# A change to a kernel

A Trainium2 kernel in raw Bass. Each change is traced through the code before it is run; then its result is given, and at the end why.

## The inputs

From the reference program:

~~~python
D_MODEL = 1024
BATCH = 1
SEQ = 512
DEPTH = 1
CHUNK = 64
EPS = 1e-6
A_HEADS = 8
A_KV_HEADS = 2
A_HEAD_DIM = 64
A_GROUP = A_HEADS // A_KV_HEADS
A_WINDOW = 128
A_WINDOW_CHUNKS = A_WINDOW // CHUNK
REL_BUCKETS = 32
REL_MAX_DIST = 128
B_HEADS = 4
B_KEY_DIM = 128
B_VAL_DIM = 128
B_CONV = 4
B_CONV_CH = 2 * B_HEADS * B_KEY_DIM + B_HEADS * B_VAL_DIM
MEM_LEN = 256
X_HEADS = 4
X_HEAD_DIM = 128
N_GROUPS = 4
EXPERTS_PER_GROUP = 8
N_EXPERTS = N_GROUPS * EXPERTS_PER_GROUP
TOP_K_IN_GROUP = 2
D_EXPERT = 256
IN_SIZES = (A_HEADS * A_HEAD_DIM, A_KV_HEADS * A_HEAD_DIM, A_KV_HEADS * A_HEAD_DIM,
            B_HEADS * B_KEY_DIM, B_HEADS * B_KEY_DIM, B_HEADS * B_VAL_DIM, B_HEADS * B_VAL_DIM,
            B_HEADS, B_HEADS, D_MODEL, D_MODEL)
IN_COLS = sum(IN_SIZES)
kernel_name = "hybrid_swa_gdn_hmoe_block"
~~~

The reference program's inputs, by name, type and shape:

~~~text
x: float32 [1, 512, 1024]
mem: float32 [1, 256, 1024]
rel_bias_table: float32 [32, 8]
norm_mix_g: float32 [1, 1024]
w_in: float32 [1, 1024, 4872]
a_sink: float32 [1, 8]
b_conv_w: float32 [1, 4, 1536]
b_A_log: float32 [1, 4]
b_dt_bias: float32 [1, 4]
b_norm_g: float32 [1, 128]
w_up_a: float32 [1, 512, 1024]
w_up_b: float32 [1, 512, 1024]
w_out: float32 [1, 1024, 1024]
norm_x_g: float32 [1, 1024]
norm_mem_g: float32 [1, 1024]
w_cq: float32 [1, 1024, 512]
w_ck: float32 [1, 1024, 512]
w_cv: float32 [1, 1024, 512]
w_co: float32 [1, 512, 1024]
norm_ffn_g: float32 [1, 1024]
w_group_router: float32 [1, 1024, 4]
b_group_router: float32 [1, 4]
w_expert_router: float32 [1, 1024, 32]
b_expert_router: float32 [1, 32]
w_exp_gate: float32 [1, 32, 1024, 256]
w_exp_up: float32 [1, 32, 1024, 256]
w_exp_down: float32 [1, 32, 256, 1024]
norm_final_g: float32 [1024]
~~~

## The kernel

This version passes the check below. Parts that the changes do not touch are left out, as marked.

~~~python
import itertools
from contextlib import ExitStack
import numpy as np
import concourse.bass as bass
from concourse import mybir
F32 = mybir.dt.float32
F32R = mybir.dt.float32r
I32 = mybir.dt.int32
ALU = mybir.AluOpType
ACT = mybir.ActivationFunctionType
AX = mybir.AxisListType.X
P = 128
T = 512
NT = T // P
D = 1024
KD = D // P
EPS = 1e-6
A_HEADS, A_DIM, WIN = 8, 64, 64
A_KEYS = 3 * WIN
BIAS_W = 192
B_HEADS = 4
X_HEADS = 4
MEM = 256
NM = MEM // P
BUCKETS = 32
EXPERTS, GROUPS, PER_GROUP, FE = 32, 4, 8, 256
CAP = 64
ROUNDS = T // CAP
ROUND_SLOTS = CAP * EXPERTS
SLOTS = T * EXPERTS
PAD_DEST = 1 << 20
PAD = 4096
U32 = mybir.dt.uint32
RT_SLOT = KD * 36 + 36
LEVELS = [1, 2, 4, 8, 16, 32, 64]
BANKS = 8
TURN = 32
RING = 3
CHUNK_W = 2048
UNROLL = 6
EW = 2 * KD * FE + 2 * D
TURNS, REST = divmod(EXPERTS, UNROLL)
DEEP = 3
LAG = 4
BIG = 1e30
C_AQ, C_AK, C_BQ, C_BZ, C_AB, C_GA, C_GB = 0, 512, 768, 2304, 2816, 2824, 3848
K_ID, K_INCL, K_STRICT, K_ONES, K_M1T, K_LEVEL = 0, 1, 2, 3, 4, 5
K_COLS = (K_LEVEL + len(LEVELS)) * P
K_IOTA = K_COLS
K_GIOTA = K_IOTA + EXPERTS
K_BUCKET = K_GIOTA + GROUPS
K_SUM = K_BUCKET + BIAS_W
K_SLOT = K_SUM + 8
K_DEST = K_SLOT + CAP
K_HALF = K_DEST + 2 * NT
K_ALL = K_HALF + 1
# ... lines 57 to 85 left out
def pieces_after(job):
    k = job[0]
    if k in ("tA", "tk", "tAT", "tv"):
        return 1
    if k in ("P", "PX") and job[1] % 2:
        return 1 if job[2] < 5 else 2
    return 2 if k in ("u", "S") or job == ("w", 1) else 0
# ... lines 93 to 103 left out
    def chunk_pair(a, b):
        out = []
        for kind in ("G", "kk", "qk", "tA", "tk", "tAT", "tv"):
            out += [(kind, a), (kind, b)]
        for n in range(1, len(LEVELS)):
            out += [("P", a, n), ("P", b, n)]
            for c in (a, b):
                out.append(("PX", c, n))
        out += [("w", c) for c in (a, b) if c]
        for c in (a, b):
            out += [("u", c)] + [("o1", c)] * (c > 0) + [("S", c)] * (c < NT - 1) + [("o2", c)]
        return out
# ... lines 116 to 119 left out
        for _ in range(pieces_after(job)):
# ... lines 121 to 129 left out
    for half in range(2):
# ... lines 131 to 147 left out
SOFTMAX_AT = {("gb", 1): 0, ("sc", 2, 0): 1, ("sc", 3, 0): 2, ("gb", 5): 3}
ON_ACT = {"o2", "tAT", "w", "u", "ty", "ga", "gb", "pt", "pv", "aq", "ak", "av", "cq", "xs", "xp"}
def split(job):
    return job[0] in ("conv", "z", "ak", "aq", "gp", "ga", "gb", "ua", "ub", "wo", "cq", "co")
def low_in_place(c):
    return c[0] in ("ua", "ub") or c == ("wo", 0) or (c[0] == "w_in" and (c[1] < C_BQ or c[1] >= C_GA))
def emptied_by(job):
    if job[0] == "gp":
        return None
    return "act" if job[0] in ON_ACT or job[:2] == ("hT", "ffn") else "dve"
# ... lines 158 to 184 left out
def program(nc, x, mem, rel_bias_table, norm_mix_g, w_in, a_sink, b_conv_w, b_A_log, b_dt_bias, b_norm_g,
# ... lines 186 to 208 left out
    place = {c: n for n, c in enumerate(chunks)}
# ... lines 210 to 221 left out
    def before_part(m):
        return split_chunks[m - 2] if m >= 2 else None
# ... lines 224 to 233 left out
    bias_rows = nc.dram_tensor("bias_rows", (A_HEADS, WIN, BIAS_W), F32, kind="Internal").ap()
    h_rows = nc.dram_tensor("h_rows", (T, D), F32, kind="Internal").ap()
    slot_dest = nc.dram_tensor("slot_dest", (SLOTS, 1), I32, kind="Internal").ap()
    y_half = nc.dram_tensor("y_half", (2 * 2 * T, D // 2), F32, kind="Internal").ap()
    with ExitStack() as ctx:
        def sb(name, shape, dt=F32):
            return ctx.enter_context(nc.sbuf_tensor(name, shape, dt))
        def sem(name):
            return ctx.enter_context(nc.semaphore(name))
        bank = ctx.enter_context(nc.psum_tensor("bank", [P, BANKS, 512], F32))
        xres = sb("xres", [P, NT, D])
        with nc.sbuf_tensor("y_hi", [P, KD, T], F32R) as y_hi:
            pass
        hT = sb("hT", [P, KD, T])
        rows = sb("rows", [P, 2, D])
        with nc.sbuf_tensor("ring_low", [P, RING, CHUNK_W], F32R) as ring_low:
            pass
        ring = sb("ring", [P, RING, CHUNK_W])
        cst = sb("cst", [P, K_SLOT])
        ids = sb("ids", [P, 2 * NT], I32)
        TINY = 984
# ... lines 255 to 257 left out
        with nc.sbuf_tensor("arena", [P, arena_words], F32) as arena:
# ... lines 259 to 264 left out
        def cutter(buf, limit, start=0):
            top = [start] if buf is not tiny else tiny_at
            def cut(words, pattern=None, **kw):
                a = buf[:, top[0]:top[0] + words]
                top[0] += words
                assert top[0] <= limit, top[0]
                return a.rearrange(pattern, **kw) if pattern else a
            return cut
# ... lines 273 to 313 left out
        gain_out = arena[:, arena_words - D:arena_words]
# ... lines 315 to 330 left out
        table = cut(A_HEADS)
        squares, var, rstd, newton = cut(20), cut(32), cut(32), cut(32)
        xstat = tiny[:, tiny_at[0]:tiny_at[0] + 16 * NT]
        th16 = [cut(16) for _ in range(14)]
        (sp_m, sp_n, g_tok, beta, g_cum, g_last, gam, e_last, e_kd, s_bk, s_bgk, s_kd, s_bv, s_q) = th16
        rk16, neg_a, o_scale, one, neg_half = cut(16), cut(B_HEADS), cut(16), cut(1), cut(1)
        ss_qk = cut(32)
        stat2, sums2, o_stat = cut(48, "p (b n) -> p b n", b=2), cut(2 * A_HEADS, "p (b n) -> p b n", b=2), cut(16)
# ... lines 339 to 347 left out
        top_e, sel_e = cut(NT * 8, "p (t n) -> p t n", t=NT), cut(2 * NT, "p (t j) -> p t j", t=NT)
        oh = [cut(128, "p (t e) -> p t e", t=NT) for _ in range(3)]
        before = cut(160, "p (t e) -> p t e", t=NT + 1)
        wgt = [cut(4), cut(4)]
        pos_f = [cut(4), cut(4)]
        slot_f = [cut(4), cut(4)]
        slot_i = [cut(4).bitcast(I32), cut(4).bitcast(I32)]
        most_f, most_i = cut(1), cut(1).bitcast(I32)
        idx_all = cut(EXPERTS).bitcast(I32)
        idx = [cut(1).bitcast(I32) for _ in range(UNROLL)]
        cut = cutter(cst, K_COLS, K_M1T * P)
        at_slot = [cut(NT * CAP, "p (t s) -> p t s", t=NT) for _ in range(2)]
        dest_of = [cut(NT * EXPERTS, "p (t e) -> p t e", t=NT) for _ in range(2)]
        junk_e = cut(EXPERTS)
        y_all = cut(EXPERTS).bitcast(I32)
        y_idx = [cut(1).bitcast(I32) for _ in range(UNROLL)]
        vec_rows = rt[:, 832:832 + P]
        bias_f = rt[:, 640:640 + BIAS_W]
        def const(k):
            return cst[:, k * P:(k + 1) * P]
        ident = const(K_ID)
        def over_heads(m):
            return m.rearrange("p (o l) -> p o l", o=1).to_broadcast([P, B_HEADS, P])
        def per_head(s, c, n=P):
            return s[:, 4 * c:4 * c + 4].rearrange("p (h o) -> p h o", o=1).to_broadcast([P, B_HEADS, n])
        x_in = [sem(f"x_in{t}") for t in range(NT)]
        first_in = sem("first_in")
        small_in, late_in = sem("small_in"), sem("late_in")
        lead_in, lead_hi, diag_ready = sem("lead_in"), sem("lead_hi"), sem("diag_ready")
        mem_in = sem("mem_in")
        gains_in = sem("gains_in")
        chunk_in = [sem(f"chunk_in{i}") for i in range(RING)]
        w_hi, w_lo = sem("w_hi"), sem("w_lo")
# ... lines 381 to 384 left out
        emptied = {"act": sem("emptied_act"), "dve": sem("emptied_dve")}
        squared = sem("squared")
        rstd_ready = sem("rstd_ready")
        rows_ready = sem("rows_ready")
# ... lines 389 to 409 left out
        merged_ready = sem("merged_ready")
        res_ready = sem("res_ready")
        grp_ready, grp_exp = sem("grp_ready"), sem("grp_exp")
        before_ready = sem("before_ready")
        oh_ready, slots_ready = sem("oh_ready"), sem("slots_ready")
        listed, list_ready, idx_ready = sem("listed"), sem("list_ready"), sem("idx_ready")
        w_rt_ready, ffn_rstd, dest_ready = sem("w_rt_ready"), sem("ffn_rstd"), sem("dest_ready")
        w_loaded = [sem(f"w_loaded{b}") for b in range(UNROLL)]
        idx_set, gathering, turning, loading = sem("idx_set"), sem("gathering"), sem("turning"), sem("loading")
        gathered = [sem(f"gathered{b}") for b in range(UNROLL)]
        turned, turned_sb = sem("turned"), sem("turned_sb")
        gu_done, gth_ready, hid_ready = sem("gu_done"), sem("gth_ready"), sem("hid_ready")
        hidT_done, hidT_ready, down_done, y_sb = sem("hidT_done"), sem("hidT_ready"), sem("down_done"), sem("y_sb")
        y_out = [sem(f"y_out{b}") for b in range(DEEP)]
        putting = sem("putting")
        put_set, y_in = sem("put_set"), [sem(f"y_in{t}") for t in range(NT)]
        more_w, more_idx_in, more_idx, more_gathered = sem("more_w"), sem("more_idx_in"), sem("more_idx"), sem("more_gathered")
        more_turned, more_turned_sb, more_gu, more_gth = sem("more_turned"), sem("more_turned_sb"), sem("more_gu"), sem("more_gth")
        more_gated, more_hid, more_hidT, more_hidT_sb = sem("more_gated"), sem("more_hid"), sem("more_hidT"), sem("more_hidT_sb")
        more_down, more_y, more_out = sem("more_down"), sem("more_y"), sem("more_out")
        fin_ready, out_done = sem("fin_ready"), sem("out_done")
        scale_ready, scaled, early_fin = sem("scale_ready"), sem("scaled"), sem("early_fin")
        step = {k: sem("step_" + k) for k in ("act", "dve", "pool")}
        def steps(eng, own):
            counted = {}
            def count(s):
                counted[s.name] = counted.get(s.name, 0) + 1
                return counted[s.name]
            def mark(ins, s=own):
                ins.then_inc(s, 1)
                count(s)
            def after(ins, s=own):
                ins.then_inc(s, 1)
                eng.wait_ge(s, count(s))
            def tell(s):
                eng.sem_inc(s, 1)
                count(s)
            return after, mark, tell, counted
        def job_done(eng, job):
            eng.wait_ge(done, at[job] + 1)
        def job_empty(eng, job):
            eng.wait_ge(emptied[emptied_by(job)], nth[job])
        def chunk(c):
            return ring[:, place[c] % RING, :]
        def chunk_free(eng, c):
            if c in part_of and not low_in_place(c):
                eng.wait_ge(w_lo, part_of[c] + 1)
            else:
                job_done(eng, last_use[c])
        def parts_free(eng, m):
            if before_part(m):
                job_done(eng, last_use[before_part(m)])
        def split_columns(c):
            return slice(0, P) if c == ("w_in", C_AK) else slice(0, 256)
        def high_of_chunk(c):
            return w_high[:, part_of[c] % 2, :]
        def interleaved(c):
            return c[0] == "w_in" and c[1] < C_AK
        def landed(c):
            same = chunks[place[c] % RING:place[c] + 1:RING]
            return 16 * sum(4 if interleaved(one) else 2 for one in same)
        def low_of_chunk(c):
            return ring_low[:, place[c] % RING, :] if low_in_place(c) else w_low[:, part_of[c] % 2, :]
        def by_row(tile):
            return tile.rearrange("p (k c) -> p k c", c=256)
        def bank_of(job):
            return bank[:, bank_index[job], :]
        def columns(tile, n, odd):
            b = LEVELS[n]
            return tile.rearrange("p h (m two b) -> p h m two b", two=2, b=b)[:, :, :, int(odd), :]
        def half_bank(o, n):
            return o[:, 0:B_HEADS * P // 2].rearrange("p (h m b) -> p h m b", h=B_HEADS, b=LEVELS[n])
        def zs_of(job):
            _, n, tp = job
            return zs[:, 2 * tp:2 * tp + 2, 2 * n:2 * n + 2, :].rearrange("p t h d -> p t (h d)")
        def scores_of(t):
            n = A_KEYS if t else P
            return xres_flat[:, A_HEADS * A_KEYS * (t % 2):][:, 0:A_HEADS * n].rearrange("p (h k) -> p h k", h=A_HEADS)
        def per_a_head(t, i, n):
            return stat2[:, t % 2, 8 * i:8 * i + 8].rearrange("p (h o) -> p h o", o=1).to_broadcast([P, A_HEADS, n])
        NORM_TILES = {"mix": 0, "mem": NT, "x": NT + NM}
        HALF = P // 2
        def vector(v):
            return v.rearrange("(k p) -> k p", p=P)
        def everywhere(v, n):
            return v.to_broadcast([P, n])
        first = [
            (cst[:, 0:P], consts[:, 0:P]), (vec_rows[0:KD, :], vector(norm_mix_g[0])),
            (vec_rows[KD:2 * KD, :], vector(norm_x_g[0])), (vec_rows[2 * KD:3 * KD, :], vector(norm_mem_g[0])),
            (vec_rows[3 * KD:3 * KD + 48, :], b_conv_w[0].rearrange("w (i p) -> (w i) p", p=P)),
            (vec_rows[3 * KD + 48:4 * KD + 48, :], vector(norm_ffn_g[0])),
        ]
        small = [
            (cst[:, P:], consts[:, P:K_SLOT]), (rt[:, RT_SLOT:RT_SLOT + CAP + 2 * NT + 1], consts[:, K_SLOT:K_ALL]), (table[0:BUCKETS, :], rel_bias_table),
            (sink, everywhere(a_sink, A_HEADS)), (a_log, everywhere(b_A_log, B_HEADS)),
            (dt_b, everywhere(b_dt_bias, B_HEADS)), (gain_b, everywhere(b_norm_g, P)),
            (w_ab[:, :, 0:8], w_in[0, :, C_AB:C_AB + 8].rearrange("(k p) c -> p k c", p=P)),
        ]
        late = [
            (w_rt[:, :, 0:GROUPS], w_group_router[0].rearrange("(k p) c -> p k c", p=P)),
            (w_rt[:, :, GROUPS:36], w_expert_router[0].rearrange("(k p) c -> p k c", p=P)),
            (b_grp, everywhere(b_group_router, GROUPS)), (b_exp, everywhere(b_expert_router, EXPERTS)),
            (gain_e, norm_ffn_g[0].rearrange("(p k) -> p k", k=KD)),
            (ids[:, :], dest_ids), (slot_dest.rearrange("(p n) o -> p (n o)", p=P), pad_list),
        ]
        FIRST, SMALL, LATE = 16 * len(first), 16 * len(small), 16 * len(late)
        def y_total(b):
            return 16 * len(range(b, EXPERTS, DEEP))
        MORE = (ROUNDS - 1) * EXPERTS
        def rounds(eng):
            with eng.Fori(1, ROUNDS, 1) as r:
                with eng.Fori(0, EXPERTS, 1) as e:
                    yield r, e, r * EXPERTS + e - EXPERTS
        block = ctx.enter_context(nc.Block())
        def chunk_source(c, lo):
            kind, c0 = c
            if kind == "ua":
                return w_up_a[0, 4 * lo:4 * lo + 256, c0:c0 + 512].rearrange("(k p) c -> p k c", p=HALF)
            w, width = {"w_in": (w_in, 256), "ub": (w_up_b, 512), "wo": (w_out, 256), "ck": (w_ck, 256),
                        "cv": (w_cv, 256), "cq": (w_cq, 256), "co": (w_co, 512)}[kind]
            return w[0, :, c0:c0 + width].rearrange("(k p) c -> p k c", p=P)[lo:lo + HALF]
        def expert_parts(b):
            w = arena[:, b * EW:(b + 1) * EW] if b < UNROLL - 1 else ring[:, :, :].rearrange("p r w -> p (r w)")
            return [w[:, 0:KD * FE].rearrange("p (k f) -> p k f", k=KD),
                    w[:, KD * FE:2 * KD * FE].rearrange("p (k f) -> p k f", k=KD),
                    w[:, 2 * KD * FE:EW].rearrange("p (k n) -> p k n", k=2)]
        def expert_sources(e):
            pick = bass.ds(e, 1) if not isinstance(e, int) else slice(e, e + 1)
            return [w_exp_gate[0, pick].rearrange("o (p k) f -> (o p) k f", k=KD),
                    w_exp_up[0, pick].rearrange("o (p k) f -> (o p) k f", k=KD),
                    w_exp_down[0, pick].rearrange("o (k p) n -> (o p) k n", p=P)]
        @block.sync
        def _(sp):
            for t in range(NT):
                sp.dma_start(xres[:, t, :], x[0, t * P:(t + 1) * P, :]).then_inc(x_in[t], 16)
            def load_part(b, i):
                sp.dma_start(expert_parts(b)[i], expert_sources(b)[i]).then_inc(w_loaded[b], 16)
            for n, c in enumerate(chunks):
# ... lines 548 to 570 left out
                if n == place[("ub", 512)]:
                    job_done(sp, ("pt", NT - 1, 3))
                    for t in range(NT):
                        sp.dma_start(xres[:, t, :], x[0, t * P:(t + 1) * P, :]).then_inc(x_in[t], 16)
                if n == place[("wo", 768)]:
                    sp.wait_ge(merged_ready, KD)
# ... lines 577 to 595 left out
            for i in range(3):
                load_part(4, i)
            sp.dma_start(gain_out, norm_final_g.rearrange("(o d) -> o d", o=1).to_broadcast([P, D])).then_inc(gains_in, 16)
            def load_expert(i, b):
                parts, sources = expert_parts(b), expert_sources(i * UNROLL + b)
                sp.wait_ge(w_loaded[(b - 2) % UNROLL], i * 48 + (48 if b >= 2 else 0))
                sp.sem_inc(loading, 1)
                sp.wait_ge(gu_done, i * UNROLL + (b + 1 - UNROLL))
                for n in range(2):
                    sp.dma_start(parts[n], sources[n]).then_inc(w_loaded[b], 16)
                sp.wait_ge(down_done, i * UNROLL + (b + 1 - UNROLL))
                sp.dma_start(parts[2], sources[2]).then_inc(w_loaded[b], 16)
# ... lines 608 to 614 left out
                sp.wait_ge(down_done, EXPERTS)
                sp.wait_ge(listed, 16 * 2 * NT)
                for r, e, n in rounds(sp):
                    sp.wait_ge(more_down, n + 1)
                    for lo in (0, CAP):
                        sp.dma_start(y_all[lo:lo + CAP, :], slot_dest.rearrange("(s e) o -> s (e o)", e=EXPERTS)[bass.ds(r * CAP, CAP), :]).then_inc(more_idx_in, 16)
                    for part, src in zip(expert_parts(UNROLL - 1), expert_sources(e)):
                        sp.dma_start(part, src).then_inc(more_w, 16)
                sp.wait_ge(more_out, 16 * MORE)
            for b in range(DEEP):
                sp.wait_ge(y_out[b], y_total(b))
            y_of_tile = y_half.rearrange("(j t p h) c -> t p j (h c)", j=2, t=NT, h=2)
            for t in range(NT):
                for j in range(2):
                    sp.dma_start(arena[:, (2 * t + j) * D:(2 * t + j + 1) * D], y_of_tile[t, :, j, :]).then_inc(y_in[t], 16)
            for t in range(NT):
                sp.wait_ge(*((early_fin, t + 1) if t < 2 else (fin_ready, t - 1)))
                sp.dma_start(out[0, t * P:(t + 1) * P, :], xres[:, t, :]).then_inc(out_done, 16)
            sp.wait_ge(out_done, 16 * NT)
        @block.gpsimd
        def _(pool):
            after, _, _, _ = steps(pool, step["pool"])
            after(pool.memset(w_ab[:, :, 8:32], 0.0), ab_clear)
            after(pool.memset(neg_half, -0.5))
            def low_part(m):
                c = split_chunks[m]
                if not low_in_place(c):
                    parts_free(pool, m)
                pool.wait_ge(chunk_in[place[c] % RING], landed(c))
                pool.wait_ge(w_hi, m + 1)
                low, full, high = [by_row(tile)[:, :, split_columns(c)] for tile in (low_of_chunk(c), chunk(c), high_of_chunk(c).bitcast(F32))]
                after(pool.tensor_tensor(low, full, high, ALU.subtract), w_lo)
            def low_of_hT(phase, t):
                pool.wait_ge(h_hi_ready[phase], 2 * t + 2)
                s = (slice(0, P), slice(4, KD), slice(t * P, (t + 1) * P))
                after(pool.tensor_tensor(h_lo[s], hT[s], h_hi[s].bitcast(F32), ALU.subtract), pool_lo_ready[phase])
            lead = chunk(split_chunks[0])
            for half, ready in enumerate((lead_hi, w_hi)):
                s = slice(half * CHUNK_W // 2, (half + 1) * CHUNK_W // 2)
                pool.wait_ge(ready, 1)
                after(pool.tensor_tensor(w_low[:, 0, s], lead[:, s], w_high[:, 0, s].bitcast(F32), ALU.subtract), w_lo if half else step["pool"])
            for t in range(NT):
                low_of_hT("mix", t)
            job_done(pool, ("hT", "mix", NT - 1, 1))
            for job in jobs:
# ... lines 660 to 662 left out
                if job == ("z", 0, 0):
                    pool.wait_ge(squared, NT)
                    after(pool.memset(bias[:, :, :], -BIG), bias_clear)
                    pool.wait_ge(small_in, SMALL)
# ... lines 667 to 701 left out
                if k == "co" and c == 1:
                    n = 10 + job[1]
                    v, y, y2 = var[:, n:n + 1], rstd[:, n:n + 1], newton[:, n:n + 1]
                    pool.wait_ge(squared, n + 1)
                    after(pool.tensor_scalar(v, squares[:, n:n + 1], 1.0 / D, EPS, ALU.mult, ALU.add))
                    after(pool.tensor_tensor(y, v, neg_half, ALU.pow))
# ... lines 708 to 724 left out
            def column(table, rows_of, i, b):
                e = i * UNROLL + b
                return table[rows_of, e:e + 1] if isinstance(i, int) else table[rows_of, bass.ds(e, 1)]
            def gather(i, b):
                if not isinstance(i, int) or i * UNROLL + b >= DEEP:
                    pool.wait_ge(turned, i * UNROLL + (b + 1 - DEEP))
                pool.tensor_copy(idx[b][0:CAP, :], column(idx_all, slice(0, CAP), i, b)).then_inc(idx_set, 1)
                pool.wait_ge(idx_set, i * UNROLL + b + 1)
                pool.sem_inc(gathering, 1)
                pool.indirect_dma_start(out=xg[:, b % DEEP, :], out_offset=None, in_=h_rows,
                                        in_offset=bass.IndirectOffsetOnAxis(ap=idx[b][0:CAP, :], axis=0),
                                        bounds_check=last_row, oob_is_err=False).then_inc(gathered[b], 16)
            def scatter(at_y, y, s):
                pool.indirect_dma_start(out=y_half, out_offset=bass.IndirectOffsetOnAxis(ap=at_y, axis=0),
                                        in_=ysb[:, y, :], in_offset=None, bounds_check=last_half, oob_is_err=False).then_inc(s, 16)
            def put(i, b):
                e1 = i * UNROLL + (b + 1)
                pool.tensor_copy(y_idx[b], column(y_all, slice(0, P), i, b)).then_inc(put_set, 1)
                pool.wait_ge(put_set, e1)
                pool.wait_ge(y_sb, e1 + 2)
                pool.sem_inc(putting, 1)
                scatter(y_idx[b], b % DEEP, y_out[b % DEEP])
# ... lines 747 to 763 left out
            with pool.If(most > CAP):
# ... lines 765 to 769 left out
                for r, e, n in rounds(pool):
# ... lines 771 to 779 left out
                    pool.wait_ge(more_idx, n * 5 + 4)
                    pool.sem_inc(gathering, 1)
                    pool.tensor_tensor(idx[0][0:CAP, :], y_idx[1][0:CAP, :], idx[1][0:CAP, :], ALU.subtract).then_inc(more_idx, 1)
                    pool.wait_ge(more_idx, n * 5 + 5)
                    pool.sem_inc(gathering, 1)
                    pool.indirect_dma_start(out=xg[:, 0, :], out_offset=None, in_=h_rows,
                                            in_offset=bass.IndirectOffsetOnAxis(ap=idx[0][0:CAP, :], axis=0),
                                            bounds_check=last_row, oob_is_err=False).then_inc(more_gathered, 16)
                    pool.wait_ge(more_y, n + 2)
                    pool.sem_inc(gathering, 1)
                    scatter(y_idx[0], 0, more_out)
                    pool.wait_ge(more_out, n * 16 + 16)
            for t in range(2):
                pool.wait_ge(scaled, t + 1)
                pool.wait_ge(gains_in, 16)
                after(pool.tensor_tensor(xres[:, t, :], xres[:, t, :], gain_out, ALU.mult), early_fin)
        @block.tensor
        def _(pe):
            def chunk_here(c):
                pe.wait_ge(chunk_in[place[c] % RING], landed(c))
            def sums(o, pairs):
                for n, (l, r) in enumerate(pairs):
                    ins = pe.matmul(o, l, r, start=(n == 0), stop=(n == len(pairs) - 1))
                return ins
            def split_sums(o, pairs, count=None, place=0):
                count = count or len(pairs)
                for n, ((l_hi, l_lo), (r_hi, r_lo)) in enumerate(pairs, place):
                    pe.matmul(o, l_hi, r_hi, start=(n == 0), stop=False)
                    pe.matmul(o, l_hi, r_lo, start=False, stop=False)
                    ins = pe.matmul(o, l_lo, r_hi, start=False, stop=(n == count - 1))
                return ins
            def w_parts(c, kk, lo, n, k=KD):
                start = kk * (CHUNK_W // k) + lo
                return [part[:, start:start + n] for part in (high_of_chunk(c), low_of_chunk(c))]
            def y_parts(kk):
                return y_hi[:, kk, :], y_lo[:, kk, :]
            def h_parts(kk, columns=slice(0, T)):
                return h_hi[:, kk, columns], h_lo[:, kk, columns]
            def wide(c, k=KD):
                return chunk(c).rearrange("p (k c) -> p k c", k=k)
# ... lines 820 to 1013 left out
                        def merged_parts(kk):
                            if (q, tp, i) == (0, 0, 0):
                                pe.wait_ge(h_lo_ready["m"], kk + 1)
                            return h_parts(kk, slice(t * P, (t + 1) * P))
# ... lines 1018 to 1096 left out
            def turn(b, s):
                pe.sem_inc(turning, 1)
                for kk in range(KD):
                    src = xg[:, b % DEEP, :].rearrange("p (d k) -> p k d", k=KD)[:, kk, :]
                    ins = pe.transpose(bank[:, 0, CAP * kk:CAP * kk + CAP], src, ident[0:CAP, 0:CAP])
                ins.then_inc(s, 1)
            def turn_rows(i, b):
                pe.wait_ge(gathered[b], 16 * i + 16)
                turn(b, turned)
            def gate_up(b, x, s):
                gate, up, _ = expert_parts(b)
                for kk in range(KD):
                    for half in range(2):
                        for n, w in enumerate((gate, up)):
                            ins = pe.matmul(bank[CAP * half:CAP * half + CAP, 1, P * n:P * n + P], xgT[:, x, kk, :],
                                            w[:, kk, P * half:P * half + P], start=(kk == 0 and n == 0), stop=(kk == KD - 1),
                                            skip_group_check=True)
                ins.then_inc(s, 1)
            def down_rows(b, o, s):
                down = expert_parts(b)[2]
                for kk in range(2):
                    for half in range(2):
                        ins = pe.matmul(bank[CAP * half:CAP * half + CAP, o, :], hidT[:, CAP * kk:CAP * kk + CAP],
                                        down[:, kk, 512 * half:512 * half + 512], start=(kk == 0), stop=(kk == 1))
                ins.then_inc(s, 1)
            def expert(i, b, turn_next):
                e1 = i * UNROLL + b + 1
                pe.wait_ge(w_loaded[b], 48 * i + 48)
                pe.wait_ge(turned_sb, e1)
                gate_up(b, b % 2, gu_done)
                turn_next()
                pe.wait_ge(hid_ready, e1)
                pe.transpose(bank[:, 2, 0:P], hid, ident).then_inc(hidT_done, 1)
                pe.wait_ge(hidT_ready, e1)
                pe.wait_ge(y_sb, e1)
                down_rows(b, 4 + b % 2, down_done)
            turn_rows(0, 0)
            with pe.Fori(0, TURNS, 1) as i:
                for b in range(UNROLL):
                    expert(i, b, lambda: turn_rows(i + (b + 1) // UNROLL, (b + 1) % UNROLL))
            for b in range(REST):
                expert(TURNS, b, lambda: turn_rows(TURNS, b + 1) if b + 1 < REST else None)
            most = pe.value_load(most_i[0:1, :], min_val=0, max_val=T)
            with pe.If(most > CAP):
                pe.sem_inc(more_down, 1)
                pe.wait_ge(y_sb, EXPERTS + 2)
                for r, e, n in rounds(pe):
                    pe.wait_ge(more_gathered, n * 16 + 16)
                    turn(0, more_turned)
                    pe.wait_ge(more_w, n * 48 + 48)
                    pe.wait_ge(more_turned_sb, n + 1)
                    gate_up(UNROLL - 1, 0, more_gu)
                    pe.wait_ge(more_hid, n + 1)
                    pe.transpose(bank[:, 2, 0:P], hid, ident).then_inc(more_hidT, 1)
                    pe.wait_ge(more_hidT_sb, n + 1)
                    pe.wait_ge(more_y, n + 1)
                    down_rows(UNROLL - 1, 4, more_down)
        @block.scalar
        def _(act):
            after, _, _, _ = steps(act, step["act"])
            def copy(o, i, s, scale=1.0):
                after(nc.scalar.activation(o, i, ACT.Copy, scale=scale), s)
            for dst, src in first:
                act.dma_start(dst, src).then_inc(first_in, 16)
            def high_part(m):
                c = split_chunks[m]
                parts_free(act, m)
                act.wait_ge(chunk_in[place[c] % RING], landed(c))
                copy(*(by_row(tile)[:, :, split_columns(c)] for tile in (high_of_chunk(c), chunk(c))), w_hi)
            def high_of_hT(phase, t):
                for q in range(2):
                    job_empty(act, ("hT", phase, t, q))
                    copy(h_hi[:, 4 * q:4 * q + 4, t * P:(t + 1) * P], hT[:, 4 * q:4 * q + 4, t * P:(t + 1) * P], h_hi_ready[phase])
            def norm_rows(phase, tiles, source):
                base = NORM_TILES[phase]
                for t in range(tiles) if phase != "x" else []:
                    dst = rows[:, t % 2, :] if phase != "mem" else o_flat
                    if phase == "mix":
                        act.wait_ge(x_in[t], 16)
                    after(nc.scalar.activation(dst, source(t), ACT.Square, accum_out=squares[:, base + t:base + t + 1]), squared)
                if phase == "mix":
                    lead = chunk(split_chunks[0])
                    for half, (landed, n, ready) in enumerate(((lead_in, 16, lead_hi), (chunk_in[0], 32, w_hi))):
                        s = slice(half * CHUNK_W // 2, (half + 1) * CHUNK_W // 2)
                        act.wait_ge(landed, n)
                        copy(w_high[:, 0, s], lead[:, s], ready)
# ... lines 1183 to 1197 left out
            for n, job in enumerate(jobs):
# ... lines 1199 to 1212 left out
                if k == "bias":
                    act.wait_ge(biasf_ready, 1)
                    act.dma_start(bias_rows, bias_f[0:A_HEADS, :].rearrange("p (o c) -> p o c", o=1).to_broadcast([A_HEADS, WIN, BIAS_W])).then_inc(bias_out, 16)
                if job == ("conv", 8):
                    act.wait_ge(bias_out, 16)
# ... lines 1218 to 1341 left out
            def act_experts(i, count):
                for b in range(count):
                    e1, y = i * UNROLL + b + 1, b % DEEP
                    act.wait_ge(gu_done, e1)
                    nc.scalar.activation(gate_th, bank[:, 1, 0:P], ACT.Tanh, scale=0.5).then_inc(gth_ready, 1)
                    act.wait_ge(down_done, e1)
                    if not isinstance(i, int) or i * UNROLL + b >= DEEP:
                        act.wait_ge(y_out[y], i * (16 * UNROLL // DEEP) + 16 * (b // DEEP))
                    nc.scalar.activation(ysb[:, y, :], bank[:, 4 + b % 2, :], ACT.Copy).then_inc(y_sb, 1)
            for b in range(2):
                act.wait_ge(hrow_out[b], 16 * NT // 2)
# ... lines 1353 to 1356 left out
            most = act.value_load(most_i[0:1, :], min_val=0, max_val=T)
            with act.If(most > CAP):
                act.sem_inc(more_y, 1)
                for b in range(DEEP):
                    act.wait_ge(y_out[b], y_total(b))
                for r, e, n in rounds(act):
                    act.wait_ge(more_gu, n + 1)
                    nc.scalar.activation(gate_th, bank[:, 1, 0:P], ACT.Tanh, scale=0.5).then_inc(more_gth, 1)
                    act.wait_ge(more_down, n + 2)
                    nc.scalar.activation(ysb[:, 0, :], bank[:, 4, :], ACT.Copy).then_inc(more_y, 1)
            for b in range(DEEP):
                act.wait_ge(y_out[b], y_total(b))
            for t in range(NT):
                act.wait_ge(res_ready, 1 + t)
                after(nc.scalar.activation(rows[:, t % 2, :], xres[:, t, :], ACT.Square, accum_out=squares[:, 14 + t:15 + t]), squared)
                if t == 2:
                    act.wait_ge(scale_ready, 1)
                    for n in range(2):
                        after(nc.scalar.activation(xres[:, n, :], xres[:, n, :], ACT.Copy, scale=rstd[:, 14 + n:15 + n]), scaled)
        @block.vector
        def _(dve):
            after, mark, tell, counted = steps(dve, step["dve"])
            tt, ts, stt = nc.vector.tensor_tensor, nc.vector.tensor_scalar, nc.vector.scalar_tensor_tensor
            e = emptied["dve"]
            def rsqrt(o, v, n, s=None):
                tmp = newton[:, 0:n]
                after(ts(o.bitcast(I32), v.bitcast(I32), 1, None, ALU.arith_shift_right))
                after(ts(o.bitcast(I32), o.bitcast(I32), -1.0, 1597463007.0, ALU.mult, ALU.add))
                for i in range(3):
                    after(tt(tmp, o, o, ALU.mult))
                    after(stt(out=tmp, in0=tmp, scalar=-0.5, in1=v, op0=ALU.mult, op1=ALU.mult))
                    after(stt(out=o, in0=tmp, scalar=1.5, in1=o, op0=ALU.add, op1=ALU.mult), (s if i == 2 else None) or step["dve"])
            def rms(base, n, s=None):
                dve.wait_ge(squared, base + n)
                after(ts(var[:, 0:n], squares[:, base:base + n], 1.0 / D, EPS, ALU.mult, ALU.add))
                rsqrt(rstd[:, base:base + n], var[:, 0:n], n, s)
            after(nc.vector.memset(one, 1.0))
            for t in range(0, NT, 2):
                rms(t, 2)
                if t == 0:
                    dve.wait_ge(first_in, FIRST)
                for tile in (t, t + 1):
                    after(ts(diag[:, tile], ident, rstd[:, tile:tile + 1], None, ALU.mult), diag_ready)
            def tap(i, s):
                n = 3 * KD + 12 * (3 - s) + i
                return cols[:, n:n + 1]
            def silu(i):
                dve.wait_ge(th_ready, i + 1)
                after(stt(out=qkv[:, i, :], in0=conv_th[:, i % 2, :], scalar=1.0, in1=conv_y[:, i % 2, :], op0=ALU.add, op1=ALU.mult), silu_ready)
            def low_of_hT(phase, t):
                dve.wait_ge(h_hi_ready[phase], 2 * t + 1)
                s = (slice(0, P), slice(0, 4), slice(t * P, (t + 1) * P))
                after(tt(h_lo[s], hT[s], h_hi[s].bitcast(F32), ALU.subtract), h_lo_ready[phase])
            for job in jobs:
# ... lines 1411 to 1651 left out
                if k == "pos":
                    for j in range(2):
                        after(stt(out=junk_e, in0=oh[j][:, c, :], scalar=1.0, in1=o[:, 0:EXPERTS], op0=ALU.mult, op1=ALU.mult, accum_out=pos_f[j][:, c:c + 1]))
                    tell(e)
                    for j in range(2):
                        after(ts(at_slot[j][:, c, :], slot_iota, pos_f[j][:, c:c + 1], None, ALU.is_equal), list_ready if j else step["dve"])
                if k == "ls":
                    after(ts(junk_e[0:CAP, :], o[0:CAP, 0:EXPERTS], float(T - PAD), -float(T), ALU.is_ge, ALU.mult))
                    after(stt(out=idx_all[0:CAP, :], in0=o[0:CAP, 0:EXPERTS], scalar=float(PAD), in1=junk_e[0:CAP, :], op0=ALU.add, op1=ALU.add), idx_ready)
                    after(ts(y_all, o[:, 0:EXPERTS], 2.0, half_id, ALU.mult, ALU.add), idx_ready)
                    tell(e)
                    bc = lambda a, n: a.rearrange("p (t o) -> p t o", o=1).to_broadcast([P, NT, n])
                    largest = top_e[:, :, 0]
                    after(nc.vector.tensor_reduce(r6, l_g[:, :, 0:GROUPS], AX, ALU.max))
                    after(tt(g1[:, :, :], l_g[:, :, 0:GROUPS], bc(r6, GROUPS), ALU.subtract), grp_ready)
                    after(tt(r4, top_e[:, :, 1], largest, ALU.subtract), grp_ready)
                    for j in range(2):
                        after(stt(out=slot_f[j], in0=pos_f[j], scalar=float(EXPERTS), in1=sel_e[:, :, j], op0=ALU.mult, op1=ALU.add))
                        after(nc.vector.tensor_copy(slot_i[j], slot_f[j]), slots_ready)
                if k == "most":
                    after(nc.vector.tensor_reduce(most_f, o[:, 0:EXPERTS], AX, ALU.max))
                    after(nc.vector.tensor_copy(most_i, most_f))
                    tell(e)
                    dve.wait_ge(grp_exp, 2)
                    after(nc.vector.tensor_reduce(r5, g1[:, :, :], AX, ALU.add))
                    after(ts(r6, r4, 1.0, None, ALU.add))
                    after(tt(r5, r5, r6, ALU.mult))
                    after(nc.vector.reciprocal(wgt[0], r5))
                    after(tt(wgt[1], wgt[0], r4, ALU.mult))
            gain_slots = gain_e.rearrange("p (k o) -> p k o", o=1).to_broadcast([P, KD, CAP])
            def dve_experts(i, count):
                for b in range(count):
                    e1 = i * UNROLL + b + 1
                    dve.wait_ge(turned, e1)
                    tt(xgT[:, b % 2, :, :], bank[:, 0, :].rearrange("p (k s) -> p k s", k=KD), gain_slots, ALU.mult).then_inc(turned_sb, 1)
                    dve.wait_ge(gth_ready, e1)
                    nc.vector.scalar_tensor_tensor(out=gated, in0=gate_th, scalar=1.0, in1=bank[:, 1, 0:P], op0=ALU.add, op1=ALU.mult).then_inc(step["dve"], 1)
                    dve.wait_ge(step["dve"], e1 + counted[step["dve"].name])
                    nc.vector.scalar_tensor_tensor(out=hid, in0=gated, scalar=0.5, in1=bank[:, 1, P:2 * P], op0=ALU.mult, op1=ALU.mult).then_inc(hid_ready, 1)
                    dve.wait_ge(hidT_done, e1)
                    nc.vector.tensor_copy(hidT, bank[:, 2, 0:P]).then_inc(hidT_ready, 1)
            with dve.Fori(0, TURNS, 1) as i:
                dve_experts(i, UNROLL)
            dve_experts(TURNS, REST)
            counted[step["dve"].name] += EXPERTS
            most = dve.value_load(most_i[0:1, :], min_val=0, max_val=T)
            with dve.If(most > CAP):
                for r, e, n in rounds(dve):
                    dve.wait_ge(more_turned, n + 1)
                    tt(xgT[:, 0, :, :], bank[:, 0, :].rearrange("p (k s) -> p k s", k=KD), gain_slots, ALU.mult).then_inc(more_turned_sb, 1)
                    dve.wait_ge(more_gth, n + 1)
                    nc.vector.scalar_tensor_tensor(out=gated, in0=gate_th, scalar=1.0, in1=bank[:, 1, 0:P], op0=ALU.add, op1=ALU.mult).then_inc(more_gated, 1)
                    dve.wait_ge(more_gated, n + 1)
                    nc.vector.scalar_tensor_tensor(out=hid, in0=gated, scalar=0.5, in1=bank[:, 1, P:2 * P], op0=ALU.mult, op1=ALU.mult).then_inc(more_hid, 1)
                    dve.wait_ge(more_hidT, n + 1)
                    nc.vector.tensor_copy(hidT, bank[:, 2, 0:P]).then_inc(more_hidT_sb, 1)
            dve.wait_ge(gains_in, 16)
            def add(t):
                for j in range(2):
                    dve.wait_ge(y_in[t], 32)
                    ins = stt(out=xres[:, t, :], in0=arena[:, (2 * t + j) * D:(2 * t + j + 1) * D], scalar=wgt[j][:, t:t + 1], in1=xres[:, t, :], op0=ALU.mult, op1=ALU.add)
                    after(ins, res_ready if j else step["dve"])
            for t in range(2):
                add(t)
            add(2)
            rms(14, 2, scale_ready)
            add(3)
            rms(16, 2)
            for t in (2, 3):
                after(stt(out=xres[:, t, :], in0=xres[:, t, :], scalar=rstd[:, 14 + t:15 + t], in1=gain_out, op0=ALU.mult, op1=ALU.mult), fin_ready)
_INS = ['x', 'mem', 'rel_bias_table', 'norm_mix_g', 'w_in', 'a_sink', 'b_conv_w', 'b_A_log', 'b_dt_bias', 'b_norm_g', 'w_up_a', 'w_up_b', 'w_out', 'norm_x_g', 'norm_mem_g', 'w_cq', 'w_ck', 'w_cv', 'w_co', 'norm_ffn_g', 'w_group_router', 'b_group_router', 'w_expert_router', 'b_expert_router', 'w_exp_gate', 'w_exp_up', 'w_exp_down', 'norm_final_g']
def kernel(**inputs):
    import concourse.bacc as bacc
    from concourse.bass_utils import run_bass_kernel_spmd
    nc = bacc.Bacc("TRN2", target_bir_lowering=False, num_devices=1)
    named = [(n, np.ascontiguousarray(inputs[n])) for n in _INS]
    named += list(zip(("consts", "dest_ids", "pad_list"), constants()))
    arrays, args = {}, []
    for name, a in named:
        arrays[f"in_{name}"] = a
        args.append(nc.dram_tensor(f"in_{name}", a.shape, mybir.dt.from_np(a.dtype), kind="ExternalInput").ap())
    args.append(nc.dram_tensor("result", (1, T, D), F32, kind="ExternalOutput").ap())
    program(nc, *args)
    r = run_bass_kernel_spmd(nc, [arrays], core_ids=[0])
    return r.results[0]["result"]
~~~

## The check

Each version is built for the chip and then run in the instruction-level simulator with its race detector on. The run must end, and the outputs must be finite and agree with the reference within bounds. A version can fail by a data race, a semaphore race, a deadlock, NaN or inf, wrong values, a read of memory that it has not written, or a refusal by the build. The simulator fills memory that was never written with NaN and refuses most reads of bytes that still belong to an earlier tile.

## Change 1, to the kernel above

~~~diff
--- before.py
+++ after.py
@@ -357,6 +357,7 @@
         idx = [cut(1).bitcast(I32) for _ in range(UNROLL)]
         cut = cutter(cst, K_COLS, K_M1T * P)
         at_slot = [cut(NT * CAP, "p (t s) -> p t s", t=NT) for _ in range(2)]
+        y_weight = [one.rearrange("p t s -> p (t s)").rearrange("p (t l) -> p t l", t=2) for one in at_slot]
         dest_of = [cut(NT * EXPERTS, "p (t e) -> p t e", t=NT) for _ in range(2)]
         junk_e = cut(EXPERTS)
         y_all = cut(EXPERTS).bitcast(I32)
@@ -422,13 +423,14 @@
         hidT_done, hidT_ready, down_done, y_sb = sem("hidT_done"), sem("hidT_ready"), sem("down_done"), sem("y_sb")
         y_out = [sem(f"y_out{b}") for b in range(DEEP)]
         putting = sem("putting")
-        put_set, y_in = sem("put_set"), [sem(f"y_in{t}") for t in range(NT)]
+        put_set, y_in = sem("put_set"), [[sem(f"y_in{t}_{j}") for j in range(2)] for t in range(NT)]
         more_w, more_idx_in, more_idx, more_gathered = sem("more_w"), sem("more_idx_in"), sem("more_idx"), sem("more_gathered")
         more_turned, more_turned_sb, more_gu, more_gth = sem("more_turned"), sem("more_turned_sb"), sem("more_gu"), sem("more_gth")
         more_gated, more_hid, more_hidT, more_hidT_sb = sem("more_gated"), sem("more_hid"), sem("more_hidT"), sem("more_hidT_sb")
         more_down, more_y, more_out = sem("more_down"), sem("more_y"), sem("more_out")
         fin_ready, out_done = sem("fin_ready"), sem("out_done")
-        scale_ready, scaled, early_fin = sem("scale_ready"), sem("scaled"), sem("early_fin")
+        weights_ready, summed = sem("weights_ready"), sem("summed")
+        var_ready, root_ready = sem("var_ready"), sem("root_ready")
         step = {k: sem("step_" + k) for k in ("act", "dve", "pool")}
         def steps(eng, own):
             counted = {}
@@ -513,6 +515,12 @@
             (ids[:, :], dest_ids), (slot_dest.rearrange("(p n) o -> p (n o)", p=P), pad_list),
         ]
         FIRST, SMALL, LATE = 16 * len(first), 16 * len(small), 16 * len(late)
+        LAST_ORDER = (2, 0, 3, 1)
+        def y_rows(t, j):
+            return arena[:, (2 * t + j) * D:(2 * t + j + 1) * D]
+        def sum_banks(t):
+            first = 6 if t == 2 else 0
+            return bank[:, first:first + 2, :]
         def y_total(b):
             return 16 * len(range(b, EXPERTS, DEEP))
         MORE = (ROUNDS - 1) * EXPERTS
@@ -624,11 +632,11 @@
             for b in range(DEEP):
                 sp.wait_ge(y_out[b], y_total(b))
             y_of_tile = y_half.rearrange("(j t p h) c -> t p j (h c)", j=2, t=NT, h=2)
-            for t in range(NT):
+            for t in LAST_ORDER:
                 for j in range(2):
-                    sp.dma_start(arena[:, (2 * t + j) * D:(2 * t + j + 1) * D], y_of_tile[t, :, j, :]).then_inc(y_in[t], 16)
-            for t in range(NT):
-                sp.wait_ge(*((early_fin, t + 1) if t < 2 else (fin_ready, t - 1)))
+                    sp.dma_start(y_rows(t, j), y_of_tile[t, :, j, :]).then_inc(y_in[t][j], 16)
+            for n, t in enumerate(LAST_ORDER):
+                sp.wait_ge(fin_ready, n + 1)
                 sp.dma_start(out[0, t * P:(t + 1) * P, :], xres[:, t, :]).then_inc(out_done, 16)
             sp.wait_ge(out_done, 16 * NT)
         @block.gpsimd
@@ -789,10 +797,9 @@
                     pool.sem_inc(gathering, 1)
                     scatter(y_idx[0], 0, more_out)
                     pool.wait_ge(more_out, n * 16 + 16)
-            for t in range(2):
-                pool.wait_ge(scaled, t + 1)
-                pool.wait_ge(gains_in, 16)
-                after(pool.tensor_tensor(xres[:, t, :], xres[:, t, :], gain_out, ALU.mult), early_fin)
+            for n in range(2):
+                pool.wait_ge(var_ready, n + 1)
+                after(pool.tensor_tensor(rstd[:, 14 + 2 * n:16 + 2 * n], var[:, 2 * n:2 * n + 2], neg_half.to_broadcast([P, 2]), ALU.pow), root_ready)
         @block.tensor
         def _(pe):
             def chunk_here(c):
@@ -1151,6 +1158,18 @@
                     pe.wait_ge(more_hidT_sb, n + 1)
                     pe.wait_ge(more_y, n + 1)
                     down_rows(UNROLL - 1, 4, more_down)
+            pe.wait_ge(weights_ready, 1)
+            for t in (2, 3):
+                for half in range(2):
+                    pe.matmul(sum_banks(t)[:, half, :], ident, xres[:, t, 512 * half:512 * half + 512], start=True, stop=False)
+            for _ in range(4):
+                pe.matmul(bank[:, 3, :], ident, cst[:, 0:512], start=True, stop=True)
+            for t in (2, 3):
+                for j in range(2):
+                    pe.wait_ge(y_in[t][j], 16)
+                    for half in range(2):
+                        ins = pe.matmul(sum_banks(t)[:, half, :], y_weight[j][:, t - 2, :], y_rows(t, j)[:, 512 * half:512 * half + 512], start=False, stop=(j == 1))
+                ins.then_inc(summed, 1)
         @block.scalar
         def _(act):
             after, _, _, _ = steps(act, step["act"])
@@ -1366,13 +1385,11 @@
                     nc.scalar.activation(ysb[:, 0, :], bank[:, 4, :], ACT.Copy).then_inc(more_y, 1)
             for b in range(DEEP):
                 act.wait_ge(y_out[b], y_total(b))
-            for t in range(NT):
-                act.wait_ge(res_ready, 1 + t)
-                after(nc.scalar.activation(rows[:, t % 2, :], xres[:, t, :], ACT.Square, accum_out=squares[:, 14 + t:15 + t]), squared)
-                if t == 2:
-                    act.wait_ge(scale_ready, 1)
-                    for n in range(2):
-                        after(nc.scalar.activation(xres[:, n, :], xres[:, n, :], ACT.Copy, scale=rstd[:, 14 + n:15 + n]), scaled)
+            for n, t in enumerate(LAST_ORDER):
+                act.wait_ge(*((summed, t - 1) if t >= 2 else (res_ready, t + 1)))
+                source = sum_banks(t) if t >= 2 else xres[:, t, :].rearrange("p (h c) -> p h c", h=2)
+                junk = rows[:, n % 2, :].rearrange("p (h c) -> p h c", h=2)
+                after(nc.scalar.activation(junk, source, ACT.Square, accum_out=squares[:, 14 + n:15 + n]), squared)
         @block.vector
         def _(dve):
             after, mark, tell, counted = steps(dve, step["dve"])
@@ -1678,6 +1695,9 @@
                     after(tt(r5, r5, r6, ALU.mult))
                     after(nc.vector.reciprocal(wgt[0], r5))
                     after(tt(wgt[1], wgt[0], r4, ALU.mult))
+                    for j, t in itertools.product(range(2), (2, 3)):
+                        ins = ts(y_weight[j][:, t - 2, :], ident, wgt[j][:, t:t + 1], None, ALU.mult)
+                        after(ins, weights_ready if (j, t) == (1, 3) else step["dve"])
             gain_slots = gain_e.rearrange("p (k o) -> p k o", o=1).to_broadcast([P, KD, CAP])
             def dve_experts(i, count):
                 for b in range(count):
@@ -1708,17 +1728,27 @@
             dve.wait_ge(gains_in, 16)
             def add(t):
                 for j in range(2):
-                    dve.wait_ge(y_in[t], 32)
-                    ins = stt(out=xres[:, t, :], in0=arena[:, (2 * t + j) * D:(2 * t + j + 1) * D], scalar=wgt[j][:, t:t + 1], in1=xres[:, t, :], op0=ALU.mult, op1=ALU.add)
+                    dve.wait_ge(y_in[t][j], 16)
+                    ins = stt(out=xres[:, t, :], in0=y_rows(t, j), scalar=wgt[j][:, t:t + 1], in1=xres[:, t, :], op0=ALU.mult, op1=ALU.add)
                     after(ins, res_ready if j else step["dve"])
-            for t in range(2):
-                add(t)
-            add(2)
-            rms(14, 2, scale_ready)
-            add(3)
-            rms(16, 2)
-            for t in (2, 3):
-                after(stt(out=xres[:, t, :], in0=xres[:, t, :], scalar=rstd[:, 14 + t:15 + t], in1=gain_out, op0=ALU.mult, op1=ALU.mult), fin_ready)
+            def finish(a, b):
+                n = slice(14 + a, 14 + b)
+                v, y, y2 = var[:, a:b], rstd[:, n], newton[:, a:b]
+                dve.wait_ge(squared, 14 + b)
+                after(ts(v, squares[:, n], 1.0 / D, EPS, ALU.mult, ALU.add), var_ready)
+                dve.wait_ge(root_ready, b // 2)
+                after(tt(y2, y, y, ALU.mult))
+                after(stt(out=y2, in0=y2, scalar=-0.5, in1=v, op0=ALU.mult, op1=ALU.mult))
+                after(stt(out=y, in0=y2, scalar=1.5, in1=y, op0=ALU.add, op1=ALU.mult))
+                for place in range(a, b):
+                    t = LAST_ORDER[place]
+                    halves = lambda tile: tile.rearrange("p (h c) -> p h c", h=2)
+                    source = sum_banks(t) if t >= 2 else halves(xres[:, t, :])
+                    after(stt(out=halves(xres[:, t, :]), in0=source, scalar=rstd[:, 14 + place:15 + place], in1=halves(gain_out), op0=ALU.mult, op1=ALU.mult), fin_ready)
+            add(0)
+            finish(0, 2)
+            add(1)
+            finish(2, 4)
 _INS = ['x', 'mem', 'rel_bias_table', 'norm_mix_g', 'w_in', 'a_sink', 'b_conv_w', 'b_A_log', 'b_dt_bias', 'b_norm_g', 'w_up_a', 'w_up_b', 'w_out', 'norm_x_g', 'norm_mem_g', 'w_cq', 'w_ck', 'w_cv', 'w_co', 'norm_ffn_g', 'w_group_router', 'b_group_router', 'w_expert_router', 'b_expert_router', 'w_exp_gate', 'w_exp_up', 'w_exp_down', 'norm_final_g']
 def kernel(**inputs):
     import concourse.bacc as bacc
~~~

### Trace

1. Hunks in order.
- `y_weight[j]`: new `[P,2,128]` view of `at_slot[j]`.
- `y_in`: 4 semaphores become 8. `scale_ready`, `scaled`, `early_fin` go; `weights_ready`, `summed`, `var_ready`, `root_ready` come.
- `LAST_ORDER`, `y_rows`, `sum_banks` (t=2: banks 6,7; t=3: banks 0,1).
- SP: loads and stores follow 2,0,3,1; stores wait on `fin_ready`.
- Pool: gain multiply removed; pow over two columns added.
- PE: 4 identity matmuls, 4 filler matmuls into bank 3, 8 weighted matmuls, `summed`.
- ACT: squares in the new order, two of them from PSUM.
- DVE: four diagonal writes in job `most`; `add`, `finish` replace the tail.

2. Shapes of `y_weight`. `at_slot[j]` has NT*CAP = 256 words, and the view is 2*128 = 256. The cutter starts at K_M1T*P = 512, so the views are cst columns 512:768 and 768:1024. `dest_of`, `junk_e` and `y_all` follow at 1024. No new words are cut, and nothing overlaps `ident` (0:128) or the filler operand `cst[:, 0:512]`.

3. Does PE still read `at_slot` when DVE overwrites it? The `ls` job consumes the lists, and its DVE branch reads its PSUM result. Job order is partly left out. However, `most` executes `dve.wait_ge(grp_exp, 2)`, while `grp_ready` is signalled twice inside the `ls` branch. The exponentials depend on that, so `most` comes after `ls` on DVE. DVE's handling of `ls` reads a finished matmul result, and TensorE completes matmuls in order. The overwrite is behind that read. Later printed code never writes `at_slot`.

4. Weights. `product(range(2),(2,3))` gives (0,2),(0,3),(1,2),(1,3); only the last raises `weights_ready`, to 1. Earlier ones raise `step_dve` through `after`, which counts them, so `e1 + counted[...]` in `dve_experts` stays aligned. `wgt[1]` was written under an `after`, so its pointer-scalar read is not stale. `ident` times `wgt[j][:, t]` per partition is a diagonal. With `lhsT.T @ rhs`, row p of y is scaled by weight p. Slots t-2 = 0,1 match what PE reads.

5. Are banks 0,1,6,7,3 free? Bank 0's last reader is the DVE `xgT` product, signalled by `turned_sb`, which PE waits for with e1 = 32. Bank 1 is read by ACT tanh, then by DVE up to `hid_ready`, also waited for by PE. The last expert's `turn_next` returns None, so nothing new enters bank 0. In the overflow branch `more_turned_sb` and `more_hid` do the same. Banks 4,5 may still be read by ACT, but are untouched here. Banks 3,6,7 belong only to the job phase: DVE jobs precede `turned_sb`, and ACT jobs precede `act_experts`, whose `y_sb` PE waited for. All are ordered.

6. Accumulation. Each of banks 6,7,0,1 gets one `start=True` over its full 512 columns and 128 partitions, so the PSUM bits are cleared then set across the bank. The filler has its own start in bank 3, which is another zero region. Then j=0 and j=1 with `start=False` add; `stop` only at j=1. The sum is xres + w0*y0 + w1*y1. Bank 1's earlier `skip_group_check` groups do not matter after a full-bank start. Each output is 512 fp32, one bank.

7. Could a diagonal matmul spread NaN from one row to all? Zero times NaN is NaN, so every row of y must be finite. Each token has two picks, both scattered (or by the overflow rounds). `y_rows(t,j)` is fully loaded before use: `pe.wait_ge(y_in[t][j], 16)`, one DMA per semaphore. No spread.

8. xres reads on PE. Tiles 2 and 3 are read after `weights_ready`. The routing behind `most` derives from the completed residual, and the ffn phase precedes it. DVE next writes xres[2] in `finish(0,2)` after `squared` >= 16, which needs ACT's t=2 square, which needs `summed` >= 1, behind PE's identity reads of both tiles. xres[3] follows `summed` >= 2.

9. Counts on ACT. n=0,t=2: `summed` 1. n=1,t=0: `res_ready` 1. n=2,t=3: `summed` 2. n=3,t=1: `res_ready` 2. `add(0)` and `add(1)` give exactly those increments. `squared` starts at 14 (4 mix, 2 mem, 4 x, 4 ffn, as the old base 14 confirms), reaching 16 and 18; columns 14..17 fit the 20 of `squares`.

10. `finish(0,2)`: waits 16, writes var[0:2], `var_ready`=1. Pool n=0 reads var[0:2], writes rstd[14:16], `root_ready`=1, and DVE waits b//2 = 1. `finish(2,4)`: 18, var[2:4], `var_ready`=2, rstd[16:18], `root_ready`=2. Pool touches SBUF only; `neg_half.to_broadcast([P, 2])` broadcasts a one-element dimension as `per_head` does, and the pow op is already used there. One Newton step with `-0.5*y*y*v + 1.5` refines correctly. rstd column 14+place matches squares column 14+n.

11. Deadlock question. DVE's `finish(0,2)` before `add(1)` needs ACT n=0 and n=1: PE's t=2 sum and `add(0)`. Neither waits for `add(1)`. ACT n=3 waits for `add(1)`, which follows `finish(0,2)`. SP issues all y loads before waiting for `fin_ready`. There is no cycle. `fin_ready` rises in order t=2,0,3,1, the SP order.

12. Bank conflicts in the tail. ACT reads 6,7 while PE writes 0,1. DVE reads 6,7 after `squared` 16, while ACT may read 0,1 for t=3. DVE reads 0,1 after 18, with ACT finished and PE finished by `summed` 2. Always different banks.

13. Operand rules. ACT reads `[P,2,512]` over two adjacent banks; the Trainium skill's advanced details say one instruction may read several PSUM banks. The DVE final op has one PSUM tensor input and one SBUF input, and writes SBUF. Matmul operands are fp32 SBUF. `dve.wait_ge(gains_in, 16)` remains before `gain_out` is read; Pool's copy of that wait left with its reader. Semaphores grow by five net; the total cannot be formed from printed lines.

14. Names. `place` in `finish` and `first` in `sum_banks` are function-local, and `one` in the comprehension is local, so the outer dict, list and tile survive.

15. Weighing: no fault was found. The riskiest access is the overwrite of `at_slot` by `y_weight`, closed by DVE's `job_done` wait for `ls`, ahead of `most`. Next is PE reusing banks 0 and 1, closed by `pe.wait_ge(hid_ready, e1)`. The forecast is a pass, with some doubt left for unseen job code.

Verdict before the run: it passes the check (chance of passing: 84 in 100).

### Result

The version passed the check.

## Why change 1 passed

A near version deadlocked:

~~~text
DeadlockException: Deadlock detected!
simulate(): machine quiescent with 12 timeline(s) still parked — deadlock:
  The program has branches, so an instruction said to be still to come may never run.
  Core 0: DVE is stuck at I-7800 (TensorTensor, kernel.py:1737): root_ready (Sem246) is 0 and must be >= 1. Nothing found on this core adds to it.
  Core 0: PE is stuck at I-7839 (EventSemaphore, just after kernel.py:1168): barrier_Pool_Activation_PE_DVE_SP_release (Sem97) is 0 and must be >= 1. PL I-7846 (EventSemaphore) would add 4, but comes 1 instruction after I-7845, where PL is stuck.
[cut]
~~~

From that version to this one:

~~~diff
--- before.py
+++ after.py
@@ -798,4 +798,7 @@
                     scatter(y_idx[0], 0, more_out)
                     pool.wait_ge(more_out, n * 16 + 16)
+            for n in range(2):
+                pool.wait_ge(var_ready, n + 1)
+                after(pool.tensor_tensor(rstd[:, 14 + 2 * n:16 + 2 * n], var[:, 2 * n:2 * n + 2], neg_half.to_broadcast([P, 2]), ALU.pow), root_ready)
         @block.tensor
         def _(pe):
~~~

The tail's reciprocal root now crosses engines. DVE's `finish` writes `var` and raises `var_ready`, then stops at `dve.wait_ge(root_ready, b // 2)`, which needs 1 and then 2. Pool's new loop supplies both: `pool.wait_ge(var_ready, n + 1)`, the `pow` into `rstd`, and `after(..., root_ready)`, which increments it once per trip. The same pair orders Pool's read of `var` behind DVE's write, and DVE's read of `rstd` behind Pool's.

The near version lacks exactly those three Pool lines. Its message has DVE stuck with "root_ready (Sem246) is 0 and must be >= 1" and "Nothing found on this core adds to it". PE is held only by the closing barrier, so it is a consequence. The rule comes from the code and the message: a wait needs an increment that some engine still issues.

With the loop present there is no cycle. `finish(0, 2)` needs `squared` at 16, from PE's sum of tile 2 and from `add(0)`. Neither depends on `add(1)`.

The PSUM tail also holds. Tile 2 uses banks 6 and 7, tile 3 banks 0 and 1, each opened by a full-bank `start=True`. By the Trainium skill's PSUM page, such a matmul clears the bank's written-bits, overwrites, and sets the bits of its outputs, so the later `start=False` matmuls add onto its result.

The trace in hindsight. The forecast was right. Step 10 decided it: it counts `var_ready` to 1 and 2 and `root_ready` to 1 and 2, the pair whose absence stopped the near version. Step 11 adds that no cycle exists.

The net growth of five semaphores recounts correctly: four from `y_in`, four new names, three removed. That step left the total open; the pass shows that the build accepts it, and the near version's message numbers `root_ready` as Sem246.

Steps 3 and 5 rested partly on left-out lines: the `ls` matmuls that read `at_slot`, and the job-phase use of banks 3, 6 and 7. The simulator's race detector raised nothing there. What a chip does was not run.

To carry over. When part of a computation moves to another engine behind a new pair of semaphores, find the engine that raises each one and count its increments against every wait, then check that no input of the first handoff waits for a later one.
